# A change to a kernel

A Trainium2 kernel in Tile for eight cores. Each change is traced through the code before it is run; then its result is given, and at the end why.

## The inputs

From the reference program:

~~~python
D_MODEL = 1024
BATCH = 1
SEQ = 512
DEPTH = 2
CHUNK = 64
Q_BLOCK = 128
MEM_LEN = 256
BRANCH_D = D_MODEL // 2
N_BRANCH = 3
CONV_D = BRANCH_D
CONV_K = 31
DIFF_HEADS = 4
DIFF_DH = D_MODEL // 16
DIFF_VD = 2 * DIFF_DH
DIFF_D = DIFF_HEADS * DIFF_VD
GMLP_D = BRANCH_D
GMLP_GROUPS = 4
GMLP_GD = GMLP_D // GMLP_GROUPS
GMLP_CHUNK = 128
N_REL_BUCKETS = 32
REL_MAX_DIST = 128
XATTN_HEADS = 4
XATTN_DH = D_MODEL // 8
XATTN_D = XATTN_HEADS * XATTN_DH
D_FF = 2816
FFN_K = 3
EPS = 1e-6
NEG_INF = -1e30
COL_A = 2 * CONV_D
COL_QK = DIFF_HEADS * 2 * DIFF_DH
COL_V = DIFF_D
COL_C = 2 * GMLP_D
COL_G = N_BRANCH * D_MODEL
IN_COLS = COL_A + 2 * COL_QK + COL_V + COL_C + COL_G
SPLITS = (COL_A, COL_A + COL_QK, COL_A + 2 * COL_QK, COL_A + 2 * COL_QK + COL_V, COL_A + 2 * COL_QK + COL_V + COL_C)
kernel_name = 'hybrid_chunk_causal_encoder'
~~~

The reference program's inputs, by name, type and shape, before any split over the cores:

~~~text
x: bfloat16 [1, 512, 1024]
mem: bfloat16 [1, 256, 1024]
rel_bias: bfloat16 [32, 4]
norm_mix_g: bfloat16 [2, 1024]
w_in: bfloat16 [2, 1024, 6656]
gate_b: bfloat16 [2, 3, 1024]
conv_w: bfloat16 [2, 31, 512]
conv_b: bfloat16 [2, 512]
conv_ln_g: bfloat16 [2, 512]
conv_ln_b: bfloat16 [2, 512]
lam_q1: bfloat16 [2, 64]
lam_k1: bfloat16 [2, 64]
lam_q2: bfloat16 [2, 64]
lam_k2: bfloat16 [2, 64]
subln_g: bfloat16 [2, 128]
gmlp_ln_g: bfloat16 [2, 512]
gmlp_ln_b: bfloat16 [2, 512]
w_s: bfloat16 [2, 4, 128, 128]
b_s: bfloat16 [2, 4, 128]
w_br: bfloat16 [2, 3, 512, 1024]
w_out: bfloat16 [2, 1024, 1024]
norm_xattn_g: bfloat16 [2, 1024]
norm_mem_g: bfloat16 [2, 1024]
w_xq: bfloat16 [2, 1024, 512]
w_xkv: bfloat16 [2, 1024, 1024]
w_xo: bfloat16 [2, 512, 1024]
norm_ffn_g: bfloat16 [2, 1024]
w_up: bfloat16 [2, 1024, 5632]
ffn_conv_w: bfloat16 [2, 3, 5632]
ffn_conv_b: bfloat16 [2, 5632]
w_down: bfloat16 [2, 2816, 1024]
norm_final_g: bfloat16 [1024]
~~~

## The kernel

This version passes the check below. Parts that the changes do not touch are left out, as marked.

~~~python
import math
from contextlib import ExitStack
import numpy as np
import ml_dtypes
from concourse import mybir
import concourse.bass as bass
BF = mybir.dt.bfloat16
F32 = mybir.dt.float32
FH = mybir.dt.float16
AF = mybir.ActivationFunctionType
ALU = mybir.AluOpType
AX = mybir.AxisListType
G = [list(range(8))]
# ... lines 14 to 31 left out
def kernel(tc, ins, outs):
    nc = tc.nc
    bf = ml_dtypes.bfloat16
    pid = nc.partition_id()
# ... lines 36 to 42 left out
    oh_d = nc.inline_tensor(oh[0:32].astype(bf), name="c_b")
# ... lines 44 to 47 left out
    cm_d = nc.inline_tensor(cm.astype(bf), name="c_dyn")
    wvec_d = nc.dram_tensor("wvec_scratch", [1, 640], BF)
    dbg_n = [0]
    def dbg(name, ap):
        if DEBUG is None:
            return
        shape = list(ap.shape)
        t = nc.dram_tensor("dbg_" + name, shape, ap.dtype)
        DEBUG.append("dbg_" + name)
        nc.sync.dma_start(out=t[tuple(slice(None) for _ in shape)], in_=ap)
# ... lines 58 to 66 left out
    ):
        ld = nc.sync
        def mm_tile(shape=(128, 512)):
            return pm.tile(list(shape), F32, name="mm")
        def tr_tile(shape=(128, 512), dt=FH):
            return pt.tile(list(shape), dt, name="tr")
        def bcast_load(eng, tile_ap, src_ap, n):
            eng.dma_start(out=tile_ap, in_=src_ap.unsqueeze(0).to_broadcast([n] + list(src_ap.shape)))
        xb = cp.tile([128, 512], BF, name="xb")
# ... lines 76 to 79 left out
        warm = cp.tile([128, 1], F32, name="warm")
        nc.scalar.activation(out=warm[:], in_=mhalf[:, 0:1], func=AF.Exp)
        cA = cp.tile([128, 448], BF, name="cA")
        nc.sync.dma_start(out=cA[:], in_=cA_d[:, :])
        ident, flip, id2 = cA[:, 0:128], cA[:, 128:256], cA[:, 256:320]
        def gb_load(src, nm, eng):
            t = cp.tile([128, 2, 512], BF, name=nm)
# ... lines 87 to 97 stand in the diff
        def load_win_a(l):
            w = ins["w_in"][l]
            wqk = wp.tile([128, 8, 128], BF, name="wqk")
            ld.dma_start(out=wqk[:, :, 0:64], in_=kview(w[:, bass.ds(1024 + pid * 64, 64)]))
            ld.dma_start(out=wqk[:, :, 64:128], in_=kview(w[:, bass.ds(1536 + pid * 64, 64)]))
            W["wqk"] = wqk
        def load_wv(l):
            w = ins["w_in"][l]
# ... lines 106 to 119 left out
        def load_wc(l, which=(0, 1, 2, 3)):
            w = ins["w_in"][l]
            if which[0] == 0:
                wc_ = wp.tile([128, 8, 1024], BF, name="wc", tag="wc")
                W["wc"] = wc_
            for q in which:
                ld.dma_start(out=W["wc"][:, 2 * q:2 * q + 2, :], in_=kview(w[256 * q:256 * q + 256, 2560:3584]))
        def load_br(l, which=(2, 0, 1)):
            if which[0] == 2:
                wbr_ = wp.tile([128, 3, 4, 1024], BF, name="wbr", tag="wbr")
                W["br"] = wbr_
            wbr = W["br"]
            for i in which:
                for q in range(2):
                    ld.dma_start(out=wbr[:, i, 2 * q:2 * q + 2, :], in_=kview(ins["w_br"][l, i][256 * q:256 * q + 256, :]))
        def load_out(l):
            wout = wp.tile([128, 8, 1024], BF, name="wout")
# ... lines 137 to 139 left out
        def load_x(l):
            wxx = wp.tile([128, 8192], BF, name="wxx", tag="wc")
            wxq = wxx[:, 0:4096].rearrange("p (k f) -> p k f", k=8)
            wxo = wxx[:, 4096:8192].rearrange("p (k f) -> p k f", k=4)
# ... lines 144 to 160 left out
        def hold(ap):
            nc.sync.dma_start(out=scr[:], in_=ap)
        identh = cp.tile([128, 128], FH, name="identh")
# ... lines 164 to 172 left out
        ones = cp.tile([1, 128], BF, name="ones")
        nc.gpsimd.memset(ones[:], 1.0)
        def rstd_of(src, p, n, scale, eps):
            v = tp.tile([128, 4], F32, name="rv")
            nc.vector.tensor_scalar(out=v[:p, :n], in0=src, scalar1=scale, scalar2=eps, op0=ALU.mult, op1=ALU.add)
            r = tp.tile([128, 4], F32, name="rr")
            nc.gpsimd.tensor_tensor(out=r[:p, :n], in0=v[:p, :n], in1=mhalf[:p, :n], op=ALU.pow)
            return r
# ... lines 181 to 205 stand in the diff
                if q == 1 and mid is not None:
                    mid()
                trf = pt.tile([128, 256], F32, name="tr")
                for j in range(2):
                    nc.tensor.transpose(trf[:, 128 * j:128 * j + 128], h[:, 256 * q + 128 * j:256 * q + 128 * j + 128], identf[:])
                trs.append(trf)
            return trs
        def transp_and_rstd(h, ss):
# ... lines 214 to 229 stand in the diff
            for q in range(2):
                nc.vector.tensor_tensor(out=hs[:, 256 * q:256 * q + 256].rearrange("p (m t) -> p m t", m=4),
                                        in0=trf[q][:].rearrange("p (m t) -> p m t", m=4),
                                        in1=rbs[:].unsqueeze(1).to_broadcast([128, 4, 64]), op=ALU.mult)
            return hs
        def kt_of(m):
            return 4 * (m % 2) + m // 2
        def allgather(dst, src, pat="R p f -> S p R f"):
            with tc.collective(replica_groups=G, shared_outs=[dst], sems=1) as cc:
                inc = cc.remote_dma_broadcast_einops(dst, src, remote_sem=cc.sems[0], repeat=pat)
                cc.wait_inc(cc.sems[0], inc, acquire=[dst])
        def allgather_T(dst, src):
            sv = src[:].rearrange("p (m f) -> p m f", m=8)
            with tc.collective(replica_groups=G, shared_outs=[dst[:]], sems=2) as cc:
                incs = [cc.remote_dma_broadcast_einops(dst[:, 4 * q:4 * q + 4, :], sv[:, 4 * q:4 * q + 4, :], remote_sem=cc.sems[q],
                                                       repeat="R p m f -> S p m (R f)") for q in range(2)]
                for q in range(2):
                    cc.wait_inc(cc.sems[q], incs[q], acquire=[dst[:, 4 * q:4 * q + 4, :]])
        def alltoall(dst, src, pat="R p S f -> S p R f"):
            with tc.collective(replica_groups=G, shared_outs=[dst], sems=1) as cc:
                inc = cc.remote_dma_broadcast_einops(dst, src, remote_sem=cc.sems[0], rearrange=pat)
# ... lines 251 to 284 stand in the diff
            return t
        P_glg, P_glb = row_load("gmlp_ln_g", 128), row_load("gmlp_ln_b", 128)
        load_wg(0, (2,))
        wsl = ap_.tile([64, 8, 128], BF, name="wsl", tag="h2")
        nc.sync.dma_start(out=wsl[:], in_=ins["w_s"][:, :, bass.ds((pid % 2) * 64, 64), :].rearrange("l g t s -> t (l g) s"))
        bsl = cp.tile([1, 8, 64], BF, name="bsl")
        nc.sync.dma_start(out=bsl[:], in_=ins["b_s"][:, :, bass.ds((pid % 2) * 64, 64)].rearrange("l g t -> (l g) t").unsqueeze(0))
        lamt = ap_.tile([64, 4, 2, 64], BF, name="lamt", tag="hs3")
        for i, nm in enumerate(("lam_q1", "lam_q2", "lam_k1", "lam_k2")):
# ... lines 294 to 297 left out
        clr = cp.tile([16, 128], BF, name="clr")
        nc.sync.dma_start(out=clr[0:8, :], in_=ins["conv_ln_g"][:, :].rearrange("l (k p) -> (l k) p", p=128))
        nc.sync.dma_start(out=clr[8:16, :], in_=ins["conv_ln_b"][:, :].rearrange("l (k p) -> (l k) p", p=128))
        M = {}
        def load_mem():
            M["mgr"] = cp.tile([128, 2, 8], BF, name="mgr")
            nc.sync.dma_start(out=M["mgr"][:], in_=ins["norm_mem_g"][:, :].rearrange("l (p k) -> p l k", k=8))
            memr_ = ap_.tile([128, 2, 1024], BF, name="memr", tag="dR")
# ... lines 306 to 318 stand in the diff
            memr = M["memr"]
            nc.vector.tensor_copy(out=mg[:], in_=M["mgr"][:].rearrange("p l k -> p (l k)"))
            mss = tp.tile([128, 2], F32, name="mss")
            mjunk = tp.tile([128, 1024], BF, name="mjunk", bufs=1, tag="mC")
# ... lines 323 to 325 left out
            for q in range(2):
                tr = pt.tile([128, 1024], BF, name="tr")
                for i in range(4):
                    for a in range(2):
                        nc.tensor.transpose(tr[:, 256 * i + 128 * a:256 * i + 128 * a + 128], memr[:, a, 4 * q + i::8], ident)
                nc.vector.tensor_copy(out=M["T"][:, 4 * q:4 * q + 4, :].rearrange("p k t -> p (k t)"), in_=tr[:])
            nc.vector.tensor_copy(out=mr[:], in_=mrr[:, 0:2])
        kvs = ap_.tile([128, 2, 512], FH, name="kvs")
# ... lines 334 to 341 stand in the diff
            for a in range(2):
                for hl, gw in enumerate((M["hi"][l], M["lo"][l])):
                    for k in range(8):
                        nc.tensor.matmul(pkv[:, 128 * a:128 * a + 128], lhsT=M["T"][:, k, 128 * a:128 * a + 128], rhs=gw[:, k, :],
                                         start=(hl + k == 0), stop=(hl + k == 8))
            tok = tp.tile([128, 256], F32, name="tok", tag="zT", bufs=1)
            for a in range(2):
                nc.vector.tensor_scalar(out=tok[:, 128 * a:128 * a + 128], in0=pkv[:, 128 * a:128 * a + 128], scalar1=mr[:, a:a + 1], scalar2=None, op0=ALU.mult)
            return tok
        def mem_kv_fin(l, tok):
            trk = pt.tile([128, 256], F32, name="tr")
# ... lines 353 to 360 left out
        def setup_wcol():
            tr = tr_tile(dt=BF)
# ... lines 363 to 371 left out
        def setup_gbias():
            tr = tr_tile(dt=BF)
# ... lines 374 to 377 left out
        def setup_ws():
            for l in range(DEPTH):
                tr = tr_tile(dt=BF)
# ... lines 381 to 386 left out
        def setup_lam():
            subg = cp.tile([128, 2], F32, name="subg")
            tr = tr_tile(dt=BF)
# ... lines 390 to 409 left out
        def setup_fc(fcr):
            fc = cp.tile([128, 6, 8], F32, name="fc")
            tr = tr_tile(dt=BF)
# ... lines 413 to 424 left out
        def gelu2(ps, out, shape):
# ... lines 426 to 431 left out
            th = tp.tile([128, 512], F32, name="gth", tag="fth")
# ... lines 433 to 435 left out
        for l in range(DEPTH):
# ... lines 437 to 442 left out
            cc = wcol_stack.enter_context(tc.collective(replica_groups=G, shared_outs=[cR[:], oR[:], gR[:]], sems=5))
            def exch(k, dst, src):
                inc = cc.remote_dma_broadcast_einops(dst, src, remote_sem=cc.sems[k], rearrange="R p S f -> S p R f")
                cc.wait_inc(cc.sems[k], inc, acquire=[dst])
# ... lines 447 to 455 left out
            def v_mm():
                v_ps = mm_tile()
                for m in range(8):
                    nc.tensor.matmul(v_ps[:], lhsT=hT[:, m, bass.ds((pid // 2) * 128, 128)], rhs=wc[:, kt_of(m), 512:1024], start=(m == 0), stop=(m == 7))
                return v_ps
            def v_gelu(v_ps):
                v2 = tp.tile([128, 512], F32, name="v2", bufs=1)
                gelu2(v_ps[:], v2[:], (128, 512))
                return v2
            def v_norm(v2):
                st = tp.tile([128, 6], F32, name="bst")
                nc.vector.bn_stats(out=st[:], in_=v2[:])
# ... lines 468 to 470 left out
                vh = tp.tile([128, 512], F32, name="vh", bufs=1)
                nc.vector.scalar_tensor_tensor(out=vh[:], in0=v2[:], scalar=mv[:, 0:1], in1=P_glg[:, l, :], op0=ALU.subtract, op1=ALU.mult)
                vn = tp.tile([128, 512], FH, name="vn", bufs=1)
                nc.vector.scalar_tensor_tensor(out=vn[:], in0=vh[:], scalar=r[:, 0:1], in1=P_glb[:, l, :], op0=ALU.mult, op1=ALU.add)
# ... lines 475 to 481 stand in the diff
            qT = ap_.tile([64, 512], FH, name="qT")
            kT = ap_.tile([64, 512], FH, name="kT")
            nc.scalar.activation(out=qT[:], in_=ps[0:64, :], func=AF.Identity, scale=0.125)
            nc.vector.tensor_copy(out=kT[:], in_=ps[64:128, :])
            ps = mm_tile()
            for m in range(8):
                nc.tensor.matmul(ps[:], lhsT=wa[:, kt_of(m), :], rhs=hT[:, m, :], start=(m == 0), stop=(m == 7))
# ... lines 489 to 502 left out
            def soft(i):
                n = 128 * (i + 1)
                s_ps = spss[i]
                nm = tp.tile([128, 1], F32, name="nmax")
                nc.vector.tensor_reduce(out=nm[:], in_=s_ps[:, 0:n], axis=AX.X, op=ALU.max, negate=True)
                pr = tp.tile([128, n], FH, name=f"prob{i}", bufs=1)
                nc.scalar.activation(out=pr[:], in_=s_ps[:, 0:n], func=AF.Exp, bias=nm[:], accum_out=sm[:, i:i + 1])
                prs[i] = pr
            def glu_part():
                nc.vector.scalar_tensor_tensor(out=glu[0:64, 30:542], in0=tb[:], scalar=1.0, in1=ps[0:64, :], op0=ALU.add, op1=ALU.mult)
                nc.vector.tensor_copy(out=glu[64:128, 29:541], in_=glu[0:64, 30:542])
            score(3)
            soft(3)
# ... lines 516 to 529 stand in the diff
                    nc.tensor.matmul(psv[:, 128 * t:128 * t + 128], lhsT=hT[:, m, 128 * t:128 * t + 128], rhs=wv[:, kt_of(m), :],
# ... lines 531 to 536 stand in the diff
                tr = tr_tile()
                for j in range(i + 1):
                    nc.tensor.transpose(tr[:, 128 * j:128 * j + 128], prs[i][:, 128 * j:128 * j + 128], identh[:])
                PTi = ap_.tile([128, i + 1, 128], FH, name=f"PT{i}")
                nc.vector.tensor_copy(out=PTi[:, 0:i + 1, :].rearrange("p a b -> p (a b)"), in_=tr[:, 0:n])
                PTs[i] = PTi
            c_ps = mm_tile()
# ... lines 544 to 555 left out
            o_ps = po.tile([128, 4, 128], F32, name="o_ps")
# ... lines 557 to 560 left out
            for hh in range(2):
                nc.vector.tensor_tensor(out=o_s[:, :, hh, :], in0=o_ps[64 * hh:64 * hh + 64, :, :],
                                        in1=ri[64 * hh:64 * hh + 64, :].unsqueeze(2).to_broadcast([64, 4, 128]), op=ALU.mult)
            exch(1, oR[:], o_s[:].rearrange("p i h v -> p (i h) v"))
            conv(3)
            c_s = ap_.tile([64, 4, 2, 64], FH, name="c_s")
            for hh in range(2):
# ... lines 568 to 576 stand in the diff
                subg, neglam = setup_lam()
                clc = cp.tile([128, 16], F32, name="clc")
                tr = tr_tile(dt=BF)
                nc.tensor.transpose(tr[:, 0:16], clr[:], ident[0:16, 0:16])
                nc.vector.tensor_copy(out=clc[:], in_=tr[:, 0:16])
            vn = v_norm(v2)
            gs = ap_.tile([128, 3, 8, 64], FH, name="gs")
            def gate(i):
                ps = mm_tile()
                for m in range(8):
                    nc.tensor.matmul(ps[:], lhsT=wg[:, i, kt_of(m), :], rhs=hT[:, m, :], start=(m == 0), stop=(m == 7))
                nc.scalar.activation(out=gs[:, i, :, :].rearrange("p s t -> p (s t)"), in_=ps[:], func=AF.Tanh, scale=0.5,
                                     bias=gbias[:, 3 * l + i:3 * l + i + 1])
                exch(2 + i, gR[:, i, :, :], gs[:, i, :, :])
            def sv_part():
                sv_ps = mm_tile()
                for g in range(4):
                    nc.tensor.matmul(sv_ps[:, 64 * g:64 * g + 64], lhsT=ones[:], rhs=bsl[:, 4 * l + g, :], start=True, stop=False)
                    nc.tensor.matmul(sv_ps[:, 64 * g:64 * g + 64], lhsT=vn[:, 128 * g:128 * g + 128], rhs=wsT[l][:, g, :], start=False, stop=True)
                ycT = ap_.tile([128, 4, 64], FH, name="ycT")
                nc.vector.tensor_tensor(out=ycT[:].rearrange("p a b -> p (a b)"), in0=sv_ps[:, 0:256], in1=u2[:], op=ALU.mult)
                dbg(f"yc{l}", ycT[:])
                return ycT
            gate(2)
            od = tp.tile([64, 4, 128], F32, name="od", bufs=1)
            o4 = oR[:].rearrange("p (h m) v -> p h m v", m=2)
            nc.vector.scalar_tensor_tensor(out=od[:], in0=o4[:, :, 1, :], scalar=neglam[:, l:l + 1], in1=o4[:, :, 0, :], op0=ALU.mult, op1=ALU.add)
            oss = tp.tile([64, 4], F32, name="oss")
# ... lines 605 to 612 stand in the diff
            mv = tp.tile([64, 2], F32, name="bmv2")
# ... lines 614 to 619 stand in the diff
            nc.vector.tensor_tensor(out=rdg[:], in0=identf[0:64, 0:64].unsqueeze(1).to_broadcast([64, 4, 64]),
# ... lines 621 to 628 stand in the diff
                G_x = gb_load(ins["norm_xattn_g"], "G_x", nc.sync)
                load_x(0)
                mem_T()
# ... lines 632 to 638 stand in the diff
                g_fin = cp.tile([128, 512], BF, name="g_fin")
                for h in range(2):
                    bcast_load(nc.sync, g_fin[64 * h:64 * h + 64, :], ins["norm_final_g"][512 * h:512 * h + 512], 64)
            wbr, wout = W["br"], W["out"]
            def br(i, yT):
                b_ps = mm_tile()
                for f in range(8):
                    for k in range(4):
                        nc.tensor.matmul(b_ps[:, 64 * f:64 * f + 64], lhsT=wbr[:, i, k, 128 * f:128 * f + 128], rhs=yT[:, k, :],
                                         start=(k == 0), stop=(k == 3))
                return b_ps
            def gmul(out, i, b_ps, q):
# ... lines 651 to 657 stand in the diff
            zT = tp.tile([128, 4, 64], F32, name="zT", bufs=1)
            thT = tp.tile([128, 4, 64], F32, name="thT", bufs=1)
            nc.vector.tensor_tensor(out=zT[:], in0=trz[:].rearrange("p (k t) -> p k t", k=4),
                                    in1=clc[:, 4 * l:4 * l + 4].unsqueeze(2).to_broadcast([128, 4, 64]), op=ALU.mult)
            nc.vector.tensor_tensor(out=zT[:], in0=zT[:], in1=clc[:, 8 + 4 * l:12 + 4 * l].unsqueeze(2).to_broadcast([128, 4, 64]), op=ALU.add)
            nc.scalar.activation(out=thT[:], in_=zT[:], func=AF.Tanh, scale=0.5)
# ... lines 664 to 693 stand in the diff
            allgather(kvR[:], kvs[:, l, :])
# ... lines 695 to 711 stand in the diff
                nc.scalar.copy(out=h2[:, 0, q], in_=trf[i][:])
                nc.vector.tensor_tensor(out=h2[:, 1, q], in0=trf[i][:], in1=h2[:, 0, q], op=ALU.subtract)
            rs = tp.tile([128, 1], F32, name="xrs")
            nc.vector.tensor_scalar(out=rs[:], in0=r[:, 0:1], scalar1=128 ** -0.5, scalar2=None, op0=ALU.mult)
            q_ps = mm_tile()
            for g in range(4):
                for hl in range(2):
# ... lines 719 to 724 stand in the diff
            nc.vector.tensor_tensor(out=xq[:, 1].rearrange("p a b -> p (a b)"), in0=q_ps[:, 0:256], in1=xqh, op=ALU.subtract)
            nm = tp.tile([128, 2], F32, name="xnm")
# ... lines 727 to 733 stand in the diff
                s_ps = mm_tile()
                s_pss.append(s_ps)
                for t, (a, b) in enumerate(((0, 0), (0, 1), (1, 0))):
                    for hh in range(2):
                        nc.tensor.matmul(s_ps[64 * hh:64 * hh + 64, 0:256], lhsT=xq[:, a, 2 * j + hh, :],
                                         rhs=kvR[:, 2 * j + hh, 256 * b:256 * b + 256], start=(t == 0), stop=(t == 2))
# ... lines 740 to 756 stand in the diff
                j, hh = hd // 2, hd % 2
                for mt in range(2):
# ... lines 759 to 772 stand in the diff
                fc = setup_fc(fcr)
                hold(hF[0:1, 7, 0:8])
                load_out(1)
                load_wc(1)
            wup, wdn = W["ffn"]
            acts = []
            def conv_taps(ps, y, f, t0, t1, base):
# ... lines 780 to 782 left out
                for d in (1, 2):
                    lo = max(t0, d)
                    nc.vector.scalar_tensor_tensor(out=y[:p, lo:t1], in0=ps[:p, lo - d - base:t1 - d - base], scalar=f[:, 4 * l + 2 - d:4 * l + 3 - d],
                                                   in1=y[:p, lo:t1], op0=ALU.mult, op1=ALU.add)
            def silu(p, y, th):
                nc.vector.scalar_tensor_tensor(out=y[:p, :], in0=th[:p, :], scalar=1.0, in1=y[:p, :], op0=ALU.add, op1=ALU.mult)
            for j in range(3):
                p = 128 if j < 2 else 96
                a = ap_.tile([128, 512], FH, name=f"act{j}")
                ys = []
                for gq in range(2):
# ... lines 794 to 797 left out
                    for t0, t1, base in (((0, 256, 0), (256, 512, 254)) if last else ((0, 512, 0),)):
                        ps = mm_tile()
                        for m in range(8):
                            nc.tensor.matmul(ps[:p, 0:t1 - base], lhsT=wup[:, kt_of(m), c0:c0 + p], rhs=hF[:, m, base:t1], start=(m == 0), stop=(m == 7))
                        conv_taps(ps, y, f, t0, t1, base)
                        if last:
                            nc.vector.tensor_tensor(out=a[:p, t0:t1], in0=ys[0][:p, t0:t1], in1=y[:p, t0:t1], op=ALU.mult)
                    ys.append(y)
                    if gq == 0:
                        th = tp.tile([128, 512], F32, name="fth")
# ... lines 808 to 815 stand in the diff
            dR = ap_.tile([128, 8, 512], FH, name="dR")
            for S0 in (0, 4):
                pss = {}
                for js in ((0, 1), (2,)):
                    for S in range(S0, S0 + 4):
                        if js[0] == 0:
                            pd = mm_tile()
                            pss[S] = pd
                        ps = pss[S]
# ... lines 825 to 829 left out
                        if js[0] == 2:
                            if S % 2 == 0:
                                nc.vector.tensor_copy(out=ds_[:, S, :], in_=ps[:])
                            else:
                                nc.scalar.copy(out=ds_[:, S, :], in_=ps[:])
            with tc.collective(replica_groups=G, shared_outs=[dR[:]], sems=2) as cd:
                incs = [cd.remote_dma_broadcast_einops(dR[:, :, q], ds_[:, :, q], remote_sem=cd.sems[i], rearrange="R p S f -> S p R f")
                        for i, q in enumerate(HV)]
# ... lines 838 to 869 stand in the diff
~~~

## The check

Each version is built for the chip and then run in the instruction-level simulator with its race detector on. The run must end, and the outputs must be finite and agree with the reference within bounds. A version can fail by a data race, a semaphore race, a deadlock, NaN or inf, wrong values, a read of memory that it has not written, or a refusal by the build. The simulator fills memory that was never written with NaN and refuses most reads of bytes that still belong to an earlier tile. Tile gives a tile its slot at its first write; tiles of one tag take their slots in the order in which the code first writes them, while other ready work may be reordered; a deadlock over slots is found when the kernel is built. The race detector takes semaphore waits and drains, with what follows from them, as order. Queue order serves between TensorE's matmuls and transposes, except in the row-tile case below; on another engine it does not order a compute instruction's write after an earlier compute instruction's read, whatever the distance. It also counts as data races, when nothing orders them, two engines on one PSUM bank and 32-partition quadrant, reads included; two matmuls from different row tiles of one tiling mode into one bank and quadrant; and two Pool instructions in which different Q7 cores both read or both write the same 16 partitions, the cores being counted from each operand's start partition. A wait on an engine's compute instruction covers its earlier compute instructions. Most reads of SBUF or PSUM bytes last written under another tensor's name are refused, padding included.

## Change 1, to the kernel above

~~~diff
--- before.py
+++ after.py
@@ -87,11 +87,11 @@
             for h in range(2):
                 bcast_load(eng, t[64 * h:64 * h + 64, :, :], src[:, 512 * h:512 * h + 512], 64)
             return t
-        G_mix = gb_load(ins["norm_mix_g"], "G_mix", nc.scalar)
+        G_mix = gb_load(ins["norm_mix_g"], "G_mix", nc.sync)
         tab = cp.tile([32, 1], BF, name="tab")
-        nc.scalar.dma_start(out=tab[:], in_=ins["rel_bias"][:, :])
+        nc.sync.dma_start(out=tab[:], in_=ins["rel_bias"][:, :])
         onehot = ap_.tile([32, 640], BF, name="onehot", tag="gs")
-        nc.scalar.dma_start(out=onehot[:], in_=oh_d[:, :])
+        nc.sync.dma_start(out=onehot[:], in_=oh_d[:, :])
         W = {}
         def kview(ap):
             return ap.rearrange("(k p) f -> p k f", p=128)
@@ -181,25 +181,30 @@
         X = ap_.tile([128, 512], F32, name="X")
         nc.vector.tensor_copy(out=X[:], in_=xb[:])
         HV = (slice(0, 256), slice(256, 512))
-        def add_X(ps, c):
-            for q in HV:
-                nc.vector.scalar_tensor_tensor(out=X[:, q], in0=ps[:, q], scalar=c, in1=X[:, q], op0=ALU.mult, op1=ALU.add)
-        def square_sum():
+        def upd_gain(gt, upd=None):
             ss = tp.tile([128, 2], F32, name="ss")
+            h = tp.tile([128, 512], F32, name="hx", bufs=1)
             for i, q in enumerate(HV):
+                if upd is not None:
+                    upd(i, q)
                 junk = tp.tile([128, 256], FH, name="junk")
                 nc.scalar.activation(out=junk[:], in_=X[:, q], func=AF.Square, accum_out=ss[:, i:i + 1])
-            return ss
+                nc.vector.tensor_tensor(out=h[:, q], in0=X[:, q], in1=gt[:, q], op=ALU.mult)
+            return h, ss
+        def add_from(pss, c):
+            def upd(i, q):
+                nc.vector.scalar_tensor_tensor(out=X[:, q], in0=pss[i][:, 0:256], scalar=c, in1=X[:, q], op0=ALU.mult, op1=ALU.add)
+            return upd
+        def fill(n):
+            if n > 0:
+                ps = po.tile([128, 512], F32, name="fill_ps", tag="o_ps")
+                for _ in range(n):
+                    nc.tensor.matmul(ps[:], lhsT=ident, rhs=xb[:], start=True, stop=True)
         def sumsq_rows(ss):
             ps = mm_tile()
             for i in range(2):
                 nc.tensor.matmul(ps[:, 0:1], lhsT=cmbt[:], rhs=ss[:, i:i + 1], start=(i == 0), stop=(i == 1))
             return ps
-        def gained(gt):
-            h = tp.tile([128, 512], F32, name="hx", bufs=1)
-            for q in HV:
-                nc.vector.tensor_tensor(out=h[:, q], in0=X[:, q], in1=gt[:, q], op=ALU.mult)
-            return h
         def transp_f(h, mid=None):
             trs = []
             for q in range(2):
@@ -214,16 +219,19 @@
             res = []
             trf = transp_f(h, lambda: res.append(sumsq_rows(ss)))
             return trf, rstd_of(res[0][:, 0:1], 128, 1, 1.0 / 1024, EPS)
-        def keep_warm(rhs, n):
-            ps = po.tile([128, 512], F32, name="warm_ps", tag="o_ps")
-            for _ in range(n):
-                nc.tensor.matmul(ps[:], lhsT=identh[:], rhs=rhs, start=True, stop=True)
-        def norm_T(gt, nm):
-            ss = square_sum()
-            h = gained(gt)
+        def norm_T(gt, nm, upd=None, mid=None):
+            h, ss = upd_gain(gt, upd)
+            if upd is not None:
+                fill(2)
             trf, r = transp_and_rstd(h, ss)
+            if mid is not None:
+                mid()
+            else:
+                fill(2)
             rb = mm_tile()
             nc.tensor.matmul(rb[:, 0:64], lhsT=r[:, 0:1].to_broadcast([128, 128]), rhs=id2h[:], start=True, stop=True)
+            if mid is None:
+                fill(2)
             rbs = tp.tile([128, 64], F32, name="rbs")
             nc.scalar.copy(out=rbs[:], in_=rb[:, 0:64])
             hs = ap_.tile([128, 512], FH, name=nm)
@@ -251,34 +259,37 @@
                 cc.wait_inc(cc.sems[0], inc, acquire=[dst])
         load_win_a(0)
         load_wv(0)
-        Bt = cp.tile([128, 512], BF, name="Bt")
-        wv_ps = mm_tile()
-        wv_ps2 = mm_tile()
-        nc.tensor.matmul(wv_ps[0:1, :], lhsT=tab[:, 0:1], rhs=onehot[:, 0:512], start=True, stop=True)
-        nc.tensor.matmul(wv_ps2[0:1, 0:128], lhsT=tab[:, 0:1], rhs=onehot[:, 512:640], start=True, stop=True)
-        wvec = ap_.tile([1, 640], BF, name="wvec", tag="act2")
-        nc.vector.tensor_copy(out=wvec[:, 0:512], in_=wv_ps[0:1, :])
-        nc.vector.tensor_copy(out=wvec[:, 512:640], in_=wv_ps2[0:1, 0:128])
-        nc.sync.dma_start(out=wvec_d[:, :], in_=wvec[:])
-        hs = norm_T(G_mix[:, 0, :], "hs1")
-        nc.sync.dma_start(out=Bt[:], in_=bass.AP(wvec_d, 0, [[1, 128], [1, 512]]))
-        hT = ap_.tile([128, 8, 512], FH, name="hT1", tag="hT")
-        hold(hs[0:1, 0:8])
-        keep_warm(hs[:], 6)
-        allgather_T(hT, hs)
         dynt = cp.tile([128, 66], BF, name="dynt")
-        nc.sync.dma_start(out=dynt[:], in_=cm_d[bass.ds(pid, 1)].rearrange("o p c -> (o p) c"))
+        nc.gpsimd.dma_start(out=dynt[:], in_=cm_d[bass.ds(pid, 1)].rearrange("o p c -> (o p) c"))
+        cbt = cp.tile([1, 2, 64], BF, name="cbt")
+        nc.gpsimd.dma_start(out=cbt[:], in_=ins["conv_b"][:, :].unsqueeze(0))
+        gbr = cp.tile([6, 128], BF, name="gbr")
+        nc.gpsimd.dma_start(out=gbr[:], in_=ins["gate_b"][:, :, bass.ds(pid * 128, 128)].rearrange("l a b -> (l a) b"))
         wl = cp.tile([32, 128], BF, name="wl")
         nc.gpsimd.memset(wl[:], 0.0)
         for l in range(DEPTH):
             nc.sync.dma_start(out=wl[16 * l:16 * l + 15, :], in_=ins["conv_w"][l][0:30, :].rearrange("(a b) c -> a (b c)", b=2))
             nc.sync.dma_start(out=wl[16 * l + 15:16 * l + 16, 0:64], in_=ins["conv_w"][l][30:31, :])
+        load_wc(0, (0,))
+        Bt = cp.tile([128, 512], BF, name="Bt")
+        wvec = ap_.tile([1, 640], BF, name="wvec", tag="act2")
+        wv_pss = []
+        def bias_mm():
+            wv_ps, wv_ps2 = mm_tile(), mm_tile()
+            nc.tensor.matmul(wv_ps[0:1, :], lhsT=tab[:, 0:1], rhs=onehot[:, 0:512], start=True, stop=True)
+            nc.tensor.matmul(wv_ps2[0:1, 0:128], lhsT=tab[:, 0:1], rhs=onehot[:, 512:640], start=True, stop=True)
+            wv_pss.extend((wv_ps, wv_ps2))
+        hs = norm_T(G_mix[:, 0, :], "hs1", mid=bias_mm)
+        nc.scalar.copy(out=wvec[:, 0:512], in_=wv_pss[0][0:1, :])
+        nc.scalar.copy(out=wvec[:, 512:640], in_=wv_pss[1][0:1, 0:128])
+        nc.sync.dma_start(out=wvec_d[:, :], in_=wvec[:])
+        hT = ap_.tile([128, 8, 512], FH, name="hT1", tag="hT")
+        hold(hs[0:1, 0:8])
+        fill(9)
+        allgather_T(hT, hs)
+        nc.sync.dma_start(out=Bt[:], in_=bass.AP(wvec_d, 0, [[1, 128], [1, 512]]))
         nc.gpsimd.memset(Bt[64:128, 448:512], -1e30)
-        cbt = cp.tile([1, 2, 64], BF, name="cbt")
-        nc.sync.dma_start(out=cbt[:], in_=ins["conv_b"][:, :].unsqueeze(0))
-        gbr = cp.tile([6, 128], BF, name="gbr")
-        nc.sync.dma_start(out=gbr[:], in_=ins["gate_b"][:, :, bass.ds(pid * 128, 128)].rearrange("l a b -> (l a) b"))
-        load_wc(0)
+        load_wc(0, (1, 2, 3))
         def row_load(nm, p):
             t = cp.tile([p, 2, 512], BF, name=nm + "_t")
             bcast_load(nc.sync, t[:], ins[nm][:, :], p)
@@ -306,13 +317,14 @@
             M["memr"] = memr_[:]
             m0 = ap_.tile([128, 4096], BF, name="mem0", tag="kvR0")
             m1 = ap_.tile([128, 4096], BF, name="mem1", tag="kvR1")
-            M["wkv"] = m0[:, 0:2048].rearrange("p (l k f) -> p l k f", l=2, k=8)
+            wkv1 = cp.tile([128, 8, 128], BF, name="wkv1")
+            M["wkv"] = [m0[:, 0:1024].rearrange("p (k f) -> p k f", k=8), wkv1[:]]
             M["T"] = m1[:, 0:2048].rearrange("p (k t) -> p k t", k=8)
             M["hi"] = [m[:, 2048:3072].rearrange("p (k f) -> p k f", k=8) for m in (m0, m1)]
             M["lo"] = [m[:, 3072:4096].rearrange("p (k f) -> p k f", k=8) for m in (m0, m1)]
             nc.sync.dma_start(out=M["memr"], in_=ins["mem"][0].rearrange("(a p) f -> p a f", p=128))
             for l in range(DEPTH):
-                nc.sync.dma_start(out=M["wkv"][:, l, :, :], in_=ins["w_xkv"][l].rearrange("(p k) f -> p k f", k=8))
+                nc.sync.dma_start(out=M["wkv"][l], in_=ins["w_xkv"][l].rearrange("(p k) f -> p k f", k=8))
         mg = cp.tile([128, 16], F32, name="mg")
         mr = cp.tile([128, 2], F32, name="mr")
         def mem_T():
@@ -334,8 +346,8 @@
         selt = cp.tile([128, 2], F32, name="selt")
         def mem_w(l):
             for k in range(8):
-                nc.scalar.activation(out=M["hi"][l][:, k, :], in_=M["wkv"][:, l, k, :], func=AF.Copy, scale=mg[:, 8 * l + k:8 * l + k + 1])
-                nc.vector.scalar_tensor_tensor(out=M["lo"][l][:, k, :], in0=M["wkv"][:, l, k, :], scalar=mg[:, 8 * l + k:8 * l + k + 1],
+                nc.scalar.activation(out=M["hi"][l][:, k, :], in_=M["wkv"][l][:, k, :], func=AF.Copy, scale=mg[:, 8 * l + k:8 * l + k + 1])
+                nc.vector.scalar_tensor_tensor(out=M["lo"][l][:, k, :], in0=M["wkv"][l][:, k, :], scalar=mg[:, 8 * l + k:8 * l + k + 1],
                                                in1=M["hi"][l][:, k, :], op0=ALU.mult, op1=ALU.subtract)
         def mem_kv_mm(l):
             pkv = mm_tile()
@@ -475,7 +487,7 @@
                 return vn
             if l > 0:
                 u2 = u_part()
-                keep_warm(hs[:], 3)
+                fill(3)
             ps = mm_tile()
             for m in range(8):
                 nc.tensor.matmul(ps[:], lhsT=wqk[:, kt_of(m), :], rhs=hT[:, m, :], start=(m == 0), stop=(m == 7))
@@ -516,14 +528,16 @@
             glu_part()
             score(2)
             soft(2)
-            v_ps = v_mm()
+            if l > 0:
+                v_ps = v_mm()
             score(1)
             soft(1)
             score(0)
             soft(0)
             ri = tp.tile([128, 4], F32, name="rinv")
             nc.vector.reciprocal(out=ri[:], in_=sm[:])
-            v2 = v_gelu(v_ps)
+            if l > 0:
+                v2 = v_gelu(v_ps)
             psv = mm_tile()
             for t in range(4):
                 for m in range(8):
@@ -531,6 +545,8 @@
                                      start=(m == 0), stop=(m == 7))
             V = ap_.tile([128, 4, 128], FH, name="V")
             nc.scalar.copy(out=V[:].rearrange("p a b -> p (a b)"), in_=psv[:])
+            if l == 0:
+                v_ps = v_mm()
             PTs = {}
             def ptr(i):
                 n = 128 * (i + 1)
@@ -568,9 +584,9 @@
                 nc.scalar.copy(out=c_s[:, :, hh, :], in_=c_ps[64 * hh:64 * hh + 64, 0:256].rearrange("p (b c) -> p b c", b=4))
             exch(0, cR[:], c_s[:].rearrange("p b h c -> p (b h) c"))
             if l == 0:
-                hold(c_s[0:1, 0, 0, 0:8])
                 load_mem()
-                load_br(0, (2,))
+                load_br(0, (2, 1))
+                v2 = v_gelu(v_ps)
                 u2 = u_part()
                 nc.vector.tensor_copy(out=selt[:], in_=dynt[:, 64:66])
                 setup_ws()
@@ -605,8 +621,6 @@
             ojk = tp.tile([64, 128], FH, name="ojk", bufs=1)
             for k in range(4):
                 nc.scalar.activation(out=ojk[:], in_=od[:, k, :], func=AF.Square, accum_out=oss[:, k:k + 1])
-            gate(0)
-            ycT = sv_part()
             cRf = cR[:].rearrange("p a b -> p (a b)")
             st = tp.tile([64, 6], F32, name="bst2")
             nc.vector.bn_stats(out=st[:], in_=cRf)
@@ -614,6 +628,8 @@
             nc.vector.bn_aggr(out=mv[:], in_=st[:])
             rc = rstd_of(mv[:, 1:2], 64, 1, 1.0, EPS)
             ro = rstd_of(oss[:], 64, 4, 1.0 / 128, EPS)
+            gate(0)
+            ycT = sv_part()
             za = tp.tile([64, 512], F32, name="za", bufs=1)
             nc.vector.tensor_scalar(out=za[:], in0=cRf, scalar1=mv[:, 0:1], scalar2=rc[:64, 0:1], op0=ALU.subtract, op1=ALU.mult)
             rdg = tp.tile([64, 4, 64], F32, name="rdg", bufs=1)
@@ -621,8 +637,6 @@
                                     in1=ro[:64, 0:4].unsqueeze(2).to_broadcast([64, 4, 64]), op=ALU.mult)
             gate(1)
             if l == 0:
-                hold(gs[0:1, 0, 0, 0:8])
-                load_br(0, (1,))
                 hold(gs[0:1, 1, 0, 0:8])
                 load_br(0, (0,))
                 load_out(0)
@@ -632,7 +646,6 @@
                 mem_w(0)
                 tok = mem_kv_mm(0)
                 make_diag(1)
-                mem_w(1)
                 mem_kv_fin(0, tok)
                 fcr = load_fc()
                 G_f = gb_load(ins["norm_ffn_g"], "G_f", nc.sync)
@@ -651,7 +664,6 @@
                 nc.vector.scalar_tensor_tensor(out=out[:, q], in0=gR[:, i, :, :].rearrange("p r t -> p (r t)")[:, q], scalar=1.0,
                                                in1=b_ps[:, q], op0=ALU.add, op1=ALU.mult)
             ALL = slice(0, 512)
-            bC = br(2, ycT)
             trz = pt.tile([128, 256], F32, name="tr")
             for k in range(4):
                 nc.tensor.transpose(trz[:, 64 * k:64 * k + 64], za[:, 128 * k:128 * k + 128], identf[0:64, 0:64])
@@ -664,30 +676,35 @@
             tr = pt.tile([128, 256], F32, name="tr")
             for k in range(4):
                 nc.tensor.matmul(tr[:, 64 * k:64 * k + 64], lhsT=od[:, k, :], rhs=rdg[:, k, :], start=True, stop=True)
+            bC = br(2, ycT)
             ybT = ap_.tile([128, 4, 64], FH, name="ybT")
             nc.scalar.activation(out=ybT[:].rearrange("p a b -> p (a b)"), in_=tr[:], func=AF.Identity, scale=subg[:, l:l + 1])
             yaT = ap_.tile([128, 4, 64], FH, name="yaT")
             nc.vector.scalar_tensor_tensor(out=yaT[:], in0=thT[:], scalar=1.0, in1=zT[:], op0=ALU.add, op1=ALU.mult)
             dbg(f"ya{l}", yaT[:])
             dbg(f"yb{l}", ybT[:])
-            mC = tp.tile([128, 512], F32, name="mC", bufs=1)
+            mC = tp.tile([128, 512], FH, name="mC", bufs=1)
             gmul(mC, 2, bC, ALL)
-            bB = br(1, ybT)
-            mB = tp.tile([128, 512], F32, name="mB", bufs=1, tag="v2")
-            gmul(mB, 1, bB, ALL)
-            nc.vector.tensor_tensor(out=mC[:], in0=mC[:], in1=mB[:], op=ALU.add)
-            bA = br(0, yaT)
-            mA = tp.tile([128, 512], F32, name="mA", bufs=1, tag="vh")
+            mA = tp.tile([128, 512], FH, name="mA", bufs=1, tag="vh")
+            mB = tp.tile([128, 512], FH, name="mB", bufs=1, tag="v2")
+            order = (1, 0) if l == 0 else (0, 1)
+            b1 = br(order[0], (yaT, ybT)[order[0]])
+            gmul(mA, order[0], b1, ALL)
+            nc.vector.tensor_tensor(out=mC[:], in0=mC[:], in1=mA[:], op=ALU.add)
+            b2 = br(order[1], (yaT, ybT)[order[1]])
             mT = ap_.tile([128, 8, 64], FH, name="mT")
             mTf = mT[:].rearrange("p a b -> p (a b)")
             for q in HV:
-                gmul(mA, 0, bA, q)
-                nc.vector.tensor_tensor(out=mTf[:, q], in0=mA[:, q], in1=mC[:, q], op=ALU.add)
-            w_ps = mm_tile()
-            for f in range(8):
-                for h in range(2):
-                    nc.tensor.matmul(w_ps[64 * h:64 * h + 64, :], lhsT=mT[:, f, :], rhs=wout[:, f, 512 * h:512 * h + 512],
-                                     start=(f == 0), stop=(f == 7))
+                gmul(mB, order[1], b2, q)
+                nc.vector.tensor_tensor(out=mTf[:, q], in0=mB[:, q], in1=mC[:, q], op=ALU.add)
+            fill(3)
+            w_pss = [mm_tile(), mm_tile()]
+            for f0 in (0, 4):
+                for q in range(2):
+                    for f in range(f0, f0 + 4):
+                        for h in range(2):
+                            nc.tensor.matmul(w_pss[q][64 * h:64 * h + 64, 0:256], lhsT=mT[:, f, :],
+                                             rhs=wout[:, f, 512 * h + 256 * q:512 * h + 256 * q + 256], start=(f == 0), stop=(f == 7))
             wcol_stack.close()
             dbg(f"gate{l}", gR[:].rearrange("p a r t -> p (a r) t"))
             kvR = ap_.tile([128, 8, 512], FH, name=f"kvR{l}")
@@ -695,17 +712,15 @@
             if l > 0:
                 hold(gR[0:1, 1, 0, 0:8])
                 load_x(l)
-            keep_warm(mTf, 3)
-            add_X(w_ps, 0.25)
-            dbg(f"xmix{l}", X[:])
             load_ffn(l)
             if l == 0:
                 load_win_a(1)
                 load_wv(1)
                 load_wg(1)
             wxq, wxo = W["x"]
-            h2f = gained(G_x[:, l, :])
-            ss = square_sum()
+            h2f, ss = upd_gain(G_x[:, l, :], add_from(w_pss, 0.25))
+            dbg(f"xmix{l}", X[:])
+            fill(3)
             trf, r = transp_and_rstd(h2f, ss)
             h2 = ap_.tile([128, 2, 512], FH, name="h2")
             for i, q in enumerate(HV):
@@ -719,6 +734,7 @@
                     for m in range(8):
                         nc.tensor.matmul(q_ps[:, 64 * g:64 * g + 64], lhsT=wxq[:, kt_of(m), 128 * g:128 * g + 128], rhs=h2[:, hl, 64 * m:64 * m + 64],
                                          start=(m + hl == 0), stop=(m + hl == 8))
+            fill(2)
             xq = ap_.tile([128, 2, 4, 64], FH, name="xq")
             xqh = xq[:, 0].rearrange("p a b -> p (a b)")
             nc.scalar.copy(out=xqh, in_=q_ps[:, 0:256])
@@ -727,7 +743,6 @@
             xp = tp.tile([128, 2, 256], FH, name="xp", bufs=1)
             sm = tp.tile([128, 2], F32, name="xsm")
             ri = tp.tile([128, 2], F32, name="xri")
-            tr = tr_tile()
             xPT = ap_.tile([128, 4, 128], FH, name="xPT")
             s_pss = []
             for j in range(2):
@@ -740,17 +755,21 @@
                 nc.vector.tensor_reduce(out=nm[:, j:j + 1], in_=s_ps[:, 0:256], axis=AX.X, op=ALU.max, negate=True)
                 nc.vector.tensor_scalar(out=nm[:, j:j + 1], in0=nm[:, j:j + 1], scalar1=rs[:], scalar2=None, op0=ALU.mult)
                 nc.scalar.activation(out=xp[:, j, :], in_=s_ps[:, 0:256], func=AF.Exp, scale=rs[:], bias=nm[:, j:j + 1], accum_out=sm[:, j:j + 1])
-            keep_warm(xq[:].rearrange("p a b c -> p (a b c)"), 4)
+            fill(5)
             for j in range(2):
                 nc.vector.reciprocal(out=ri[:, j:j + 1], in_=sm[:, j:j + 1])
                 nc.vector.tensor_scalar(out=xp[:, j, :], in0=xp[:, j, :], scalar1=ri[:, j:j + 1], scalar2=None, op0=ALU.mult)
+            xtrs = []
+            for j in range(2):
+                tr = tr_tile()
+                xtrs.append(tr)
                 for mt in range(2):
-                    o = (2 * j + mt) * 128
-                    nc.tensor.transpose(tr[:, o:o + 128], xp[:, j, 128 * mt:128 * mt + 128], identh[:])
+                    nc.tensor.transpose(tr[:, 128 * mt:128 * mt + 128], xp[:, j, 128 * mt:128 * mt + 128], identh[:])
                 if j == 0:
-                    nc.vector.tensor_copy(out=xPT[:, 0:2, :].rearrange("p a b -> p (a b)"), in_=tr[:, 0:256])
+                    nc.scalar.copy(out=xPT[:, 0:2, :].rearrange("p a b -> p (a b)"), in_=tr[:, 0:256])
                 else:
-                    nc.scalar.copy(out=xPT[:, 2:4, :].rearrange("p a b -> p (a b)"), in_=tr[:, 256:512])
+                    nc.vector.tensor_copy(out=xPT[:, 2:4, :].rearrange("p a b -> p (a b)"), in_=tr[:, 0:256])
+                fill(1)
             xo_ps = mm_tile()
             xoT = ap_.tile([128, 4, 64], FH, name="xoT")
             for hd in range(4):
@@ -759,14 +778,20 @@
                     nc.tensor.matmul(xo_ps[:, 64 * hd:64 * hd + 64], lhsT=kvR[:, 4 + hd, 128 * mt:128 * mt + 128],
                                      rhs=xPT[:, 2 * j + mt, 64 * hh:64 * hh + 64], start=(mt == 0), stop=(mt == 1))
             nc.scalar.copy(out=xoT[:].rearrange("p a b -> p (a b)"), in_=xo_ps[:, 0:256])
-            ps = mm_tile()
-            for k in range(4):
-                for h in range(2):
-                    nc.tensor.matmul(ps[64 * h:64 * h + 64, :], lhsT=xoT[:, k, :], rhs=wxo[:, k, 512 * h:512 * h + 512], start=(k == 0), stop=(k == 3))
-            add_X(ps, 1.0)
+            fill(2)
+            x_pss = [mm_tile(), mm_tile()]
+            for q in range(2):
+                for k in range(4):
+                    for h in range(2):
+                        nc.tensor.matmul(x_pss[q][64 * h:64 * h + 64, 0:256], lhsT=xoT[:, k, :],
+                                         rhs=wxo[:, k, 512 * h + 256 * q:512 * h + 256 * q + 256], start=(k == 0), stop=(k == 3))
+            h3 = norm_T(G_f[:, l, :], "hs3", add_from(x_pss, 1.0))
             dbg(f"xatt{l}", X[:])
-            h3 = norm_T(G_f[:, l, :], "hs3")
-            keep_warm(h3[:], 6)
+            if l == 0:
+                mem_w(1)
+                tok = mem_kv_mm(1)
+            else:
+                fill(12)
             hF = ap_.tile([128, 8, 512], FH, name="hT2", tag="hT")
             allgather_T(hF, h3)
             if l == 0:
@@ -808,8 +833,10 @@
                         nc.scalar.activation(out=th[:p, :], in_=y[:p, :], func=AF.Tanh, scale=0.5)
                         if j == 2:
                             silu(p, y, th)
+                        else:
+                            nc.gpsimd.tensor_scalar(out=th[:p, :], in0=th[:p, :], scalar1=1.0, scalar2=None, op0=ALU.add)
+                            nc.gpsimd.tensor_tensor(out=y[:p, :], in0=th[:p, :], in1=y[:p, :], op=ALU.mult)
                 if j < 2:
-                    silu(p, ys[0], th)
                     nc.gpsimd.tensor_tensor(out=a[:p, :], in0=ys[0][:p, :], in1=ys[1][:p, :], op=ALU.mult)
                 acts.append((a, p))
             ds_ = ap_.tile([128, 8, 512], FH, name="ds_", tag="hT")
@@ -838,32 +865,37 @@
                 for i, q in enumerate(HV):
                     cd.wait_inc(cd.sems[i], incs[i], acquire=[dR[:, :, q]])
             if l == 0:
-                tok = mem_kv_mm(1)
                 mem_kv_fin(1, tok)
-            else:
-                keep_warm(ds_[:, 7, :], 10)
+            fill(10)
             if l == 0:
                 hold(dR[0:1, 7, 0:8])
                 load_br(1, (2,))
-            for q in HV:
+            def upd_ffn(i, q):
                 ps = mm_tile()
                 for R in range(8):
                     nc.tensor.matmul(ps[:, 0:256], lhsT=identh[:], rhs=dR[:, R, q], start=(R == 0), stop=(R == 7))
                 nc.vector.scalar_tensor_tensor(out=X[:, q], in0=ps[:, 0:256], scalar=0.5, in1=X[:, q], op0=ALU.mult, op1=ALU.add)
-            dbg(f"xffn{l}", X[:])
             if l + 1 < DEPTH:
-                hs = norm_T(G_mix[:, l + 1, :], "hs1")
+                hs = norm_T(G_mix[:, l + 1, :], "hs1", upd_ffn)
+                dbg(f"xffn{l}", X[:])
                 hT = ap_.tile([128, 8, 512], FH, name="hT1", tag="hT")
                 allgather_T(hT, hs)
                 hold(hT[0:1, 7, 0:8])
                 load_br(1, (0, 1))
-        ss = square_sum()
+        h, ss = upd_gain(g_fin, upd_ffn)
+        dbg("xffn1", X[:])
         ps_r = sumsq_rows(ss)
         r = rstd_of(ps_r[:, 0:1], 128, 1, 1.0 / 1024, EPS)
         hfin = tp.tile([128, 512], BF, name="hfin", bufs=1)
-        nc.vector.scalar_tensor_tensor(out=hfin[:], in0=X[:], scalar=r[:, 0:1], in1=g_fin[:], op0=ALU.mult, op1=ALU.mult)
+        nc.vector.tensor_scalar(out=hfin[:, 0:256], in0=h[:, 0:256], scalar1=r[:, 0:1], scalar2=None, op0=ALU.mult)
+        nc.scalar.activation(out=hfin[:, 256:512], in_=h[:, 256:512], func=AF.Copy, scale=r[:, 0:1])
         fin = ap_.tile([128, 8, 512], BF, name="hT2", tag="hT")
-        allgather(fin[:], hfin[:])
+        with tc.collective(replica_groups=G, shared_outs=[fin[:]], sems=2) as cf:
+            incs = [cf.remote_dma_broadcast_einops(fin[:, :, q], hfin[:, q], remote_sem=cf.sems[i], repeat="R p f -> S p R f")
+                    for i, q in enumerate(HV)]
+            for i, q in enumerate(HV):
+                cf.wait_inc(cf.sems[i], incs[i], acquire=[fin[:, :, q]])
         ov = outs[0][0].rearrange("(R r) (h f) -> h r R f", R=8, h=2)
-        for h in range(2):
-            (nc.sync if h == 0 else nc.scalar).dma_start(out=ov[h], in_=fin[64 * h:64 * h + 64, :, :])
+        for q in HV:
+            for h in range(2):
+                (nc.sync if h == 0 else nc.scalar).dma_start(out=ov[h][:, :, q], in_=fin[64 * h:64 * h + 64, :, q])
~~~

### Trace

1. Hunks in order.
 - G_mix, tab and onehot loads move from the scalar to the sync queue.
 - add_X, square_sum and gained become upd_gain/add_from. keep_warm becomes fill (tag "o_ps"). norm_T gains upd and mid.
 - Start: dynt, cbt and gbr load from gpsimd, load_wc is split, and the bias matmuls go into norm_T's mid. wvec is copied by ScalarE, and Bt is read after the allgather.
 - wkv layer 1 moves to cp tile wkv1. mem_w(1) and mem_kv_mm(1) move to the end of cross-attention.
 - In layer 0, v_mm and v_gelu move later. load_br becomes (2,1) then (0).
 - gate(0)/sv_part come after rc/ro. br(2) comes after the od matmul. mA/mB/mC become fp16, and the branch order depends on l.
 - w_pss and x_pss are pairs of half-width PSUM tiles. Cross-attention uses two tr tiles.
 - silu for j<2 runs on Pool. The final norm and gather are split in halves.

2. PSUM slots of tag "mm". The FFN down loop keeps pss[S] for S0..S0+3 alive until js=(2,), so four mm tiles are live together in the passing code. trs keeps two "tr" tiles alive. Does bias_mm exceed four? In order: the sumsq ps, read by rstd_of; then wv_ps, wv_ps2, rb. That is four at most. The wvec copies do not read rb. Four is enough.

3. Layer 0's v_ps now lives from after the V copy until `v2 = v_gelu(v_ps)`, after exch(0). In the printed lines only c_ps takes an mm tile meanwhile, and c_s releases it; lines 544 to 555 are left out. psv was read by V's copy. Two live tiles are within four. For l=1 v_mm and v_gelu stay where they were, and v2 is assigned before v_norm in both layers.

4. fill writes a fresh "o_ps" tile with `lhsT=ident, rhs=xb[:]`: K=128, M=128, N=512 fp32, one bank, bf16 operands both loaded in cp. start=True each time and nobody reads it. In layer 1 fill(3) is first written before o_ps, and after o_ps comes fill(3) ahead of w_pss. o_ps is read by the two o_s multiplies, which need no later fill. No slot cycle.

5. Bias path. tab and onehot are written by sync DMAs before the matmuls; `wv_pss[0][0:1, :]` and `wv_pss[1][0:1, 0:128]` are exactly the written ranges. wvec is filled over 0..511 and 512..639, then goes to wvec_d. Can Bt read wvec_d early? The write is traced before the read, as before, and both name wvec_d; the move only lengthens the distance. The last element read is 127+511=638, inside 640. The -1e30 memset still follows Bt's DMA in code, and Tile orders the overlapping write.

6. Pool-issued DMAs: plain copies, bf16 tiles as under the former sync DMAs, so no cast. The DMA rules of the Trainium skill allow plain copies from GpSimd. pid offsets already serve on the sync and tensor queues; that a Pool queue takes them too is not shown by a printed line, though nc.partition_id() is not tied to one engine in the code. load_wc(0,(0,)) creates W["wc"] because which[0]==0; (1,2,3) then fills k=2..7. All eight k are written.

7. Memory tiles. m0 is tag kvR0, m1 is kvR1. Does mem_w(1), now after kvR0 is gathered, read dead m0 bytes? It reads `M["wkv"][1]`, which is wkv1 in cp, and writes hi[1]/lo[1] = m1[:,2048:4096]. mem_kv_mm(1) reads T = m1[:,0:2048], written by mem_T, and mr in cp. m1 is needed until then, and kvR1 is first written in layer 1. Everything about layer 1 avoids m0, which is what wkv1 is for. Only 2 KiB is added; the SBUF total cannot be formed.

8. tok is tag "zT", bufs=1. First writes: tok(0), zT of layer 0, tok(1), zT of layer 1. tok(0) is consumed by mem_kv_fin(0), zT of layer 0 by yaT before cross-attention, and tok(1) by mem_kv_fin(1, tok) before layer 1. The python name tok is not reassigned between. kvs[:,1,:] is written before its allgather.

9. w_pss. For f0=0 both q run f=0..3, then f0=4 runs f=4..7. Bank q, h=0 writes partitions 0..63 and h=1 64..127; start only at f=0, stop at 7. Does h=1's start clear h=0's bits? By the Trainium skill's PSUM page the clear covers bank × written quadrants; 0–1 and 2–3 are disjoint. Two groups alternating between banks do not touch each other. The weight columns 512h+256q.. match X[64h.., 256q..], with upd reading `pss[i][:, 0:256]`. x_pss is the same over k=0..3.

10. Branch mix. mC holds branch 2, mA order[0], mB order[1]; b1 and b2 pick (yaT, ybT)[order]. The sum of all three reaches mTf per half. mA takes tag "vh", mB "v2", both long read. Is fp16 too coarse? The sum was rounded to fp16 in mT already; two more roundings near 5e-4 relative remain small. No accumulator output is involved, so the change is elementwise. load_br (2,1) then (0) fills all of wbr.

11. upd_gain per half: X[:,q] updated, then Square into ss[:,i], then h[:,q]. Both ss columns and both halves are written before transposes. For upd_ffn each half sums eight R from dR into a new mm tile. Late binding of dR and identh is harmless, since it is called within the same trip or right after the loop.

12. Cross-attention transposes: each tr tile gets columns 0..127 and 128..255, and 0:256 is read. Two tr tiles fit the two shown live in step 2. xPT 0:2 and 2:4 are both filled.

13. Pool silu, j<2, p=128, gq=0: th+1 in place, then y=th·y. That equals the former (th+1)·y, and it precedes `a = ys[0]*ys[1]`. All operands are SBUF fp32 starting at partition 0, so each Q7 core stays on its own 16 partitions. Tanh reads y before Pool overwrites it, and Tile synchronises that pair. For j=2 silu stays on VectorE before the `last` product. PSUM is not touched by Pool.

14. Removed holds: hold(c_s) and hold(gs[0]) only copied into scr to pace the sync queue; no reader or semaphore count goes with them. load_mem takes dR, kvR0 and kvR1 slots at their first use. gate order 2, 0, 1 and exch indices are unchanged; rc and ro are live across gate(0), which makes no "rr" tile.

15. End: hfin 0:256 on VectorE, 256:512 on ScalarE Copy with a pointer scale, a form mem_w uses. cf uses two semaphores, each waited with its own inc, and acquires fin[:, :, q]. src [128,256] and dst [128,8,256] fit the pattern. The output DMA reads fin[64h..,:,q] into ov[h][:,:,q], and the four DMAs cover 512×1024. h is rebound only after hfin read it.

16. Weighing: no step followed to a failure. The riskiest new access is mem_w(1)/mem_kv_mm(1) after kvR0 has taken m0's slot; `wkv1 = cp.tile(...)` closes it, with T and hi/lo in m1. Left open are the 2 KiB of space and the hidden lines. The forecast is that the version passes.

Verdict before the run: it passes the check (chance of passing: 86 in 100).

### Result

The version passed the check.

## Why change 1 passed

A near version deadlocked:

~~~text
concourse.bass_interp.DeadlockException: Deadlock detected!
Tile kvR0_960 (needed by I-961, InstRemoteDMABroadcastHostgenTriggerAnt from kernel.py::246) is waiting for a slot of tag 'kvR0' (without tag= or offset=, a tile's tag is its name) of pool 'act' (bufs=1); all of that tag's slots are held by mem0_495.
If the tiles on a line above must be live at the same time, raise bufs= for their tag or give some of them another tag.
Core 0, ins I-962, InstRegisterAlu from kernel.py::246 deadlocked waiting for instruction I-961, InstRemoteDMABroadcastHostgenTriggerAnt from kernel.py::246 to start in instruction I-962
[cut]
~~~

From that version to this one (the hunks that bear on the fault; one other is left out):

~~~diff
--- before.py
+++ after.py
@@ -318,5 +318,6 @@
             m0 = ap_.tile([128, 4096], BF, name="mem0", tag="kvR0")
             m1 = ap_.tile([128, 4096], BF, name="mem1", tag="kvR1")
-            M["wkv"] = m0[:, 0:2048].rearrange("p (l k f) -> p l k f", l=2, k=8)
+            wkv1 = cp.tile([128, 8, 128], BF, name="wkv1")
+            M["wkv"] = [m0[:, 0:1024].rearrange("p (k f) -> p k f", k=8), wkv1[:]]
             M["T"] = m1[:, 0:2048].rearrange("p (k t) -> p k t", k=8)
             M["hi"] = [m[:, 2048:3072].rearrange("p (k f) -> p k f", k=8) for m in (m0, m1)]
@@ -324,5 +325,5 @@
             nc.sync.dma_start(out=M["memr"], in_=ins["mem"][0].rearrange("(a p) f -> p a f", p=128))
             for l in range(DEPTH):
-                nc.sync.dma_start(out=M["wkv"][:, l, :, :], in_=ins["w_xkv"][l].rearrange("(p k) f -> p k f", k=8))
+                nc.sync.dma_start(out=M["wkv"][l], in_=ins["w_xkv"][l].rearrange("(p k) f -> p k f", k=8))
         mg = cp.tile([128, 16], F32, name="mg")
         mr = cp.tile([128, 2], F32, name="mr")
@@ -346,6 +347,6 @@
         def mem_w(l):
             for k in range(8):
-                nc.scalar.activation(out=M["hi"][l][:, k, :], in_=M["wkv"][:, l, k, :], func=AF.Copy, scale=mg[:, 8 * l + k:8 * l + k + 1])
-                nc.vector.scalar_tensor_tensor(out=M["lo"][l][:, k, :], in0=M["wkv"][:, l, k, :], scalar=mg[:, 8 * l + k:8 * l + k + 1],
+                nc.scalar.activation(out=M["hi"][l][:, k, :], in_=M["wkv"][l][:, k, :], func=AF.Copy, scale=mg[:, 8 * l + k:8 * l + k + 1])
+                nc.vector.scalar_tensor_tensor(out=M["lo"][l][:, k, :], in0=M["wkv"][l][:, k, :], scalar=mg[:, 8 * l + k:8 * l + k + 1],
                                                in1=M["hi"][l][:, k, :], op0=ALU.mult, op1=ALU.subtract)
         def mem_kv_mm(l):
~~~

The riskiest move is `mem_w(1)`, now called after `norm_T(G_f[:, l, :], "hs3", ...)`, so after the layer-0 `allgather(kvR[:], kvs[:, l, :])`. `kvR0` shares tag `kvR0` with `mem0` (`m0`), and the message gives that tag one slot (`bufs=1`). The deciding rule, from the message: a tile waits for its slot until the earlier holder gives it up.

In the near version `M["wkv"]` for both layers lay in `m0[:, 0:2048]`. `mem_w(1)` therefore still read `mem0` in code placed after the gather that needs its slot. The build stopped there: `kvR0_960`, needed by I-961, waited while `mem0_495` held the slot. The rest of the cycle is likely: the late ScalarE and VectorE reads stand behind cross-attention work, such as the exponentials over scores made from `kvR`.

In this version `wkv1 = cp.tile([128, 8, 128], BF, name="wkv1")` holds layer 1's weights outside that tag, and `m0[:, 0:1024]` serves layer 0 only. The last uses of `m0` are then `mem_w(0)` and `mem_kv_mm(0)`, both ahead of the gather. `hi[1]`, `lo[1]` and `T` lie in `m1` (tag `kvR1`), whose next tile is first written in layer 1, after `mem_kv_mm(1)`. The kernel before the change had both layers in `m0` too, but called `mem_w(1)` before the gather.

On a chip. No chip run of this version is shown, and a pass in the simulator leaves that open.

The trace in hindsight. Steps 7 and 16 decided it: `mem_w(1)` after `kvR0`, closed by `wkv1`. Step 7 asked about "dead m0 bytes"; the near version shows that the danger was a slot deadlock instead.

Step 10 is false in "two more roundings": `mA`, `mB`, `mC` and the sum written back to `mC` make four. Step 5 is false in "the move only lengthens the distance": `norm_T` formerly stood between the write and the read of `wvec_d`, and now precedes the write.

The pass settles, in the build and the simulator, the doubts on Pool-queue `pid` offsets, space and precision. Steps 2 to 4 rest on pool sizes not printed, step 8 on the body of `mem_kv_fin`, step 13 on the left-out making of `y` and of `last`.

To carry over. When a read of a tile is moved past the first write of the next tile on its single-slot tag, check that every byte it reads lives under another tag; otherwise the later tile can wait for its slot for ever.
